# Ordering of the first layer norm against the first mixer-head projections, with a tidy-up where the FFN block combinations are built

A Trainium2 kernel in Tile, reviewed for correctness before it was run.

## The reference

~~~python
import math
import jax, jax.numpy as jnp
from jax import lax
import numpy as np
D_MODEL = 1024
BATCH = 1
SEQ = 1024
DEPTH = 1
DEC_BATCH = 8
DEC_SEQ = 4
PAST_LEN = 8192
PAGE_SIZE = 128
M_HEADS = 16
M_HEAD_DIM = 64
M_INNER = M_HEADS * M_HEAD_DIM
M_GROUPS = 4
M_STATE = 128
M_CONV = 4
M_CONV_DIM = M_INNER + 2 * M_GROUPS * M_STATE
M_CHUNK = 64
M_DT_MIN = 0.001
M_DT_MAX = 0.1
H_HEADS = 8
H_KEY = 128
H_VAL = 128
H_QK = H_HEADS * H_KEY
H_INNER = H_HEADS * H_VAL
H_CHUNK = 32
D_FF = 2816
ALPHA = (2.0 * DEPTH) ** 0.25
BETA = (8.0 * DEPTH) ** -0.25
EPS = 1e-5
F32 = jnp.float32
_IN_SIZES = (M_INNER, M_CONV_DIM, M_HEADS, H_QK, H_QK, H_INNER, H_INNER, D_MODEL, D_MODEL)
IN_COLS = sum(_IN_SIZES)
kernel_name = 'hybrid_ssd_hgrn2_macaron_deepnorm_step'
def _split_points():
    pts, acc = [], 0
    for s in _IN_SIZES[:-1]:
        acc += s
        pts.append(acc)
    return pts
def _tm(t):
    return jnp.moveaxis(t, 1, 0)
def _layer_norm(x, g, b):
    xf = x.astype(F32)
    mu = jnp.mean(xf, -1, keepdims=True)
    var = jnp.mean(jnp.square(xf - mu), -1, keepdims=True)
    return ((xf - mu) * lax.rsqrt(var + EPS) * g.astype(F32) + b.astype(F32)).astype(x.dtype)
def _swiglu(x, wg, wu, wd):
    return (jax.nn.silu(x @ wg) * (x @ wu)) @ wd
def _causal_conv(u, buf, w, b):
    length = u.shape[1]
    up = jnp.concatenate([buf.astype(u.dtype), u], axis=1)
    out = b + sum(up[:, k:k + length] * w[k] for k in range(M_CONV))
    return jax.nn.silu(out), up[:, length:]
def _gated_rmsnorm(y, z, w):
    g = y * jax.nn.silu(z.astype(F32))
    gg = g.reshape(g.shape[:-1] + (M_GROUPS, M_INNER // M_GROUPS))
    gg = gg * lax.rsqrt(jnp.mean(gg * gg, -1, keepdims=True) + EPS)
    return gg.reshape(g.shape) * w.astype(F32)
def _ssd(xh, dt, a, b_in, c_in, h0):
    bsz, length = xh.shape[:2]
    csz = math.gcd(length, M_CHUNK)
    nc = length // csz
    rep = M_HEADS // M_GROUPS
    x = xh.reshape(bsz, nc, csz, M_GROUPS, rep, M_HEAD_DIM)
    dt = dt.reshape(bsz, nc, csz, M_GROUPS, rep)
    bm = b_in.reshape(bsz, nc, csz, M_GROUPS, M_STATE)
    cm = c_in.reshape(bsz, nc, csz, M_GROUPS, M_STATE)
    a_cum = jnp.cumsum(dt * a.reshape(M_GROUPS, rep), axis=2)
    causal = jnp.tril(jnp.ones((csz, csz), dtype=bool))[:, :, None, None]
    seg = a_cum[:, :, :, None] - a_cum[:, :, None, :]
    decay = jnp.exp(jnp.where(causal, seg, -jnp.inf))
    cb = jnp.einsum('bctgn,bcsgn->bctsg', cm, bm)
    w_ts = cb[..., None] * decay * dt[:, :, None]
    y_intra = jnp.einsum('bctsgr,bcsgrp->bctgrp', w_ts, x)
    a_last = a_cum[:, :, -1]
    to_end = jnp.exp(a_last[:, :, None] - a_cum) * dt
    chunk_states = jnp.einsum('bcsgn,bcsgrp->bcgrpn', bm, x * to_end[..., None])
    def step(h, inp):
        dec, st, c_c, acum_c = inp
        y_c = jnp.einsum('btgn,bgrpn->btgrp', c_c, h) * jnp.exp(acum_c)[..., None]
        return dec[..., None, None] * h + st, y_c
    h_init = h0.reshape(bsz, M_GROUPS, rep, M_HEAD_DIM, M_STATE)
    h_fin, y_inter = lax.scan(step, h_init, (_tm(jnp.exp(a_last)), _tm(chunk_states), _tm(cm), _tm(a_cum)))
    y = y_intra + _tm(y_inter)
    return y.reshape(bsz, length, M_HEADS, M_HEAD_DIM), h_fin.reshape(bsz, M_HEADS, M_HEAD_DIM, M_STATE)
def _hgrn2(q, log_f, k, v, s0):
    bsz, length = q.shape[:2]
    csz = math.gcd(length, H_CHUNK)
    nc = length // csz
    shp_k = (bsz, nc, csz, H_HEADS, H_KEY)
    q = q.reshape(shp_k)
    log_f = log_f.reshape(shp_k)
    k = k.reshape(shp_k)
    v = v.reshape(bsz, nc, csz, H_HEADS, H_VAL)
    b_cum = jnp.cumsum(log_f, axis=2)
    qd = q * jnp.exp(b_cum)
    kd = k * jnp.exp(-b_cum)
    causal = jnp.tril(jnp.ones((csz, csz), dtype=bool))
    scores = jnp.where(causal, jnp.einsum('bcthk,bcshk->bchts', qd, kd), 0.0)
    y_intra = jnp.einsum('bchts,bcshv->bcthv', scores, v)
    b_last = b_cum[:, :, -1]
    k_end = k * jnp.exp(b_last[:, :, None] - b_cum)
    def step(s, inp):
        dec, ke_c, v_c, qd_c = inp
        y_c = jnp.einsum('bthk,bhkv->bthv', qd_c, s)
        s_new = dec[..., None] * s + jnp.einsum('bshk,bshv->bhkv', ke_c, v_c)
        return s_new, y_c
    s_fin, y_inter = lax.scan(step, s0, (_tm(jnp.exp(b_last)), _tm(k_end), _tm(v), _tm(qd)))
    y = y_intra + _tm(y_inter)
    return y.reshape(bsz, length, H_HEADS, H_VAL), s_fin
def _layer(x, conv_buf, ssm_h, hgrn_s, lb, w):
    (f1_wg, f1_wu, f1_wd, ln1_g, ln1_b, w_in, conv_w, conv_b, dt_bias, a_log, d_skip, m_norm_w, w_m_out,
     h_norm_w, w_h_out, w_o, ln2_g, ln2_b, f2_wg, f2_wu, f2_wd, ln3_g, ln3_b) = w
    dtype = x.dtype
    bsz, length, _ = x.shape
    x = _layer_norm(ALPHA * x + 0.5 * _swiglu(x, f1_wg, f1_wu, f1_wd), ln1_g, ln1_b)
    proj = x @ w_in
    z, xbc, dt_raw, q, f_raw, i_in, og, gate_m, gate_h = jnp.split(proj, _split_points(), axis=-1)
    xbc, new_conv = _causal_conv(xbc, conv_buf, conv_w, conv_b)
    xm, b_in, c_in = jnp.split(xbc.astype(F32), [M_INNER, M_INNER + M_GROUPS * M_STATE], axis=-1)
    xm = xm.reshape(bsz, length, M_HEADS, M_HEAD_DIM)
    dt = jax.nn.softplus(dt_raw.astype(F32) + dt_bias.astype(F32))
    a = -jnp.exp(a_log.astype(F32))
    y_ssd, new_h = _ssd(xm, dt, a, b_in.reshape(bsz, length, M_GROUPS, M_STATE),
                        c_in.reshape(bsz, length, M_GROUPS, M_STATE), ssm_h.astype(F32))
    y_m = y_ssd + d_skip.astype(F32)[:, None] * xm
    y_m = _gated_rmsnorm(y_m.reshape(bsz, length, M_INNER), z, m_norm_w).astype(dtype) @ w_m_out
    fr = f_raw.astype(F32)
    log_f = jnp.log(lb + (1.0 - lb) * jax.nn.sigmoid(fr))
    k = (1.0 - lb) * jax.nn.sigmoid(-fr)
    o, new_s = _hgrn2(q.astype(F32).reshape(bsz, length, H_HEADS, H_KEY),
                      log_f.reshape(bsz, length, H_HEADS, H_KEY),
                      k.reshape(bsz, length, H_HEADS, H_KEY),
                      i_in.astype(F32).reshape(bsz, length, H_HEADS, H_VAL), hgrn_s.astype(F32))
    o = o * lax.rsqrt(jnp.mean(o * o, -1, keepdims=True) + EPS)
    o = o.reshape(bsz, length, H_INNER) * h_norm_w.astype(F32) * jax.nn.silu(og.astype(F32))
    y_h = o.astype(dtype) @ w_h_out
    mix = jax.nn.sigmoid(gate_m) * y_m + jax.nn.sigmoid(gate_h) * y_h
    x = _layer_norm(ALPHA * x + mix @ w_o, ln2_g, ln2_b)
    x = _layer_norm(ALPHA * x + 0.5 * _swiglu(x, f2_wg, f2_wu, f2_wd), ln3_g, ln3_b)
    return x, new_conv.astype(conv_buf.dtype), new_h.astype(ssm_h.dtype), new_s.astype(hgrn_s.dtype)
def setup_inputs(seed: int = 0) -> dict:
    key = jax.random.key(seed)
    ks = iter(jax.random.split(key, 48))
    def nrm(shape, scale):
        return scale * jax.random.normal(next(ks), shape, F32)
    L = DEPTH
    dt0 = jnp.exp(jax.random.uniform(next(ks), (L, M_HEADS), F32, math.log(M_DT_MIN), math.log(M_DT_MAX)))
    dt_bias = dt0 + jnp.log(-jnp.expm1(-dt0))
    a_log = jnp.log(jax.random.uniform(next(ks), (L, M_HEADS), F32, 1.0, 16.0))
    return {
        'x_prompt': nrm((BATCH, SEQ, D_MODEL), 1.0),
        'x_sample': nrm((DEC_BATCH, DEC_SEQ, D_MODEL), 1.0),
        'state_conv': nrm((L, DEC_BATCH, M_CONV - 1, M_CONV_DIM), 1.0),
        'state_ssm': nrm((L, DEC_BATCH, M_HEADS, M_HEAD_DIM, M_STATE), 0.3),
        'state_hgrn': nrm((L, DEC_BATCH, H_HEADS, H_KEY, H_VAL), 0.3),
        'ffn1_w_gate': nrm((L, D_MODEL, D_FF), D_MODEL ** -0.5),
        'ffn1_w_up': nrm((L, D_MODEL, D_FF), D_MODEL ** -0.5),
        'ffn1_w_down': nrm((L, D_FF, D_MODEL), BETA * D_FF ** -0.5),
        'ln1_g': 1.0 + nrm((L, D_MODEL), 0.02),
        'ln1_b': nrm((L, D_MODEL), 0.01),
        'w_in': nrm((L, D_MODEL, IN_COLS), D_MODEL ** -0.5),
        'conv_w': nrm((L, M_CONV, M_CONV_DIM), M_CONV ** -0.5),
        'conv_b': nrm((L, M_CONV_DIM), 0.01),
        'dt_bias': dt_bias,
        'a_log': a_log,
        'd_skip': 1.0 + nrm((L, M_HEADS), 0.1),
        'm_norm_w': 1.0 + nrm((L, M_INNER), 0.02),
        'w_m_out': nrm((L, M_INNER, D_MODEL), BETA * M_INNER ** -0.5),
        'hgrn_lb_param': nrm((L + 1, H_QK), 0.1),
        'h_norm_w': 1.0 + nrm((L, H_INNER), 0.02),
        'w_h_out': nrm((L, H_INNER, D_MODEL), BETA * H_INNER ** -0.5),
        'w_o': nrm((L, D_MODEL, D_MODEL), BETA * D_MODEL ** -0.5),
        'ln2_g': 1.0 + nrm((L, D_MODEL), 0.02),
        'ln2_b': nrm((L, D_MODEL), 0.01),
        'ffn2_w_gate': nrm((L, D_MODEL, D_FF), D_MODEL ** -0.5),
        'ffn2_w_up': nrm((L, D_MODEL, D_FF), D_MODEL ** -0.5),
        'ffn2_w_down': nrm((L, D_FF, D_MODEL), BETA * D_FF ** -0.5),
        'ln3_g': 1.0 + nrm((L, D_MODEL), 0.02),
        'ln3_b': nrm((L, D_MODEL), 0.01),
    }
def reference(x_prompt, x_sample, state_conv, state_ssm, state_hgrn,
              ffn1_w_gate, ffn1_w_up, ffn1_w_down, ln1_g, ln1_b, w_in, conv_w, conv_b, dt_bias, a_log,
              d_skip, m_norm_w, w_m_out, hgrn_lb_param, h_norm_w, w_h_out, w_o, ln2_g, ln2_b,
              ffn2_w_gate, ffn2_w_up, ffn2_w_down, ln3_g, ln3_b):
    lb_all = jnp.cumsum(jax.nn.softmax(hgrn_lb_param.astype(F32), axis=0), axis=0)
    bp = x_prompt.shape[0]
    xp, xs = x_prompt, x_sample
    conv_p, ssm_p, hg_p, conv_s, ssm_s, hg_s = [], [], [], [], [], []
    for l in range(DEPTH):
        w = (ffn1_w_gate[l], ffn1_w_up[l], ffn1_w_down[l], ln1_g[l], ln1_b[l], w_in[l], conv_w[l], conv_b[l],
             dt_bias[l], a_log[l], d_skip[l], m_norm_w[l], w_m_out[l], h_norm_w[l], w_h_out[l], w_o[l],
             ln2_g[l], ln2_b[l], ffn2_w_gate[l], ffn2_w_up[l], ffn2_w_down[l], ln3_g[l], ln3_b[l])
        lb = lb_all[l]
        zc = jnp.zeros((bp, M_CONV - 1, M_CONV_DIM), state_conv.dtype)
        zh = jnp.zeros((bp, M_HEADS, M_HEAD_DIM, M_STATE), state_ssm.dtype)
        zs = jnp.zeros((bp, H_HEADS, H_KEY, H_VAL), state_hgrn.dtype)
        xp, cp, sp, hp = _layer(xp, zc, zh, zs, lb, w)
        xs, cs, ss, hs = _layer(xs, state_conv[l], state_ssm[l], state_hgrn[l], lb, w)
        conv_p.append(cp); ssm_p.append(sp); hg_p.append(hp)
        conv_s.append(cs); ssm_s.append(ss); hg_s.append(hs)
    return (xp, xs, jnp.stack(conv_p), jnp.stack(ssm_p), jnp.stack(hg_p),
            jnp.stack(conv_s), jnp.stack(ssm_s), jnp.stack(hg_s))
_first_inputs = setup_inputs
def setup_inputs(seed=0):
    import zlib
    import numpy as np
    out = dict(_first_inputs(seed))
    spreads = {}
    factors = {'conv_b': 2.884,
     'd_skip': 8.0,
     'm_norm_w': 8.0,
     'h_norm_w': 8.0,
     'ln2_g': 2.797,
     'ln2_b': 5.752,
     'ln3_g': 3.118,
     'ln3_b': 5.478}
    for name, (base, spread) in spreads.items():
        noise = np.random.default_rng([zlib.crc32(name.encode()), seed]).standard_normal(out[name].shape)
        drawn = base * np.exp(spread * noise) if base else spread * noise
        out[name] = __import__('jax').numpy.asarray(drawn.astype(out[name].dtype))
    for name, factor in factors.items():
        out[name] = (out[name] * factor).astype(out[name].dtype)
    return out
_narrow_inputs = setup_inputs
def setup_inputs(seed=0):
    out = dict(_narrow_inputs(seed))
    wider = {'m_norm_w': 4.23, 'h_norm_w': 6.83, 'ln3_g': 3.5, 'ln3_b': 3.51}
    for name, times in wider.items():
        mean = out[name].mean()
        out[name] = (mean + times * (out[name] - mean)).astype(out[name].dtype)
    return out
_drawn_inputs = setup_inputs
def setup_inputs(seed=0):
    import zlib
    import numpy as np
    out = dict(_drawn_inputs(seed))
    spreads = {}
    factors = {}
    for name, (base, spread) in spreads.items():
        noise = np.random.default_rng([zlib.crc32(name.encode()), seed]).standard_normal(out[name].shape)
        drawn = base * np.exp(spread * noise) if base else spread * noise
        out[name] = __import__('jax').numpy.asarray(drawn.astype(out[name].dtype))
    for name, factor in factors.items():
        out[name] = (out[name] * factor).astype(out[name].dtype)
    return out
~~~

## The kernel before

This version read memory that it had not written, or went out of bounds:

~~~text
RuntimeError: Attempt to read data for sbuf tensor xh0_7885 (id: 1014) accessed memory that's potentially conflicting with
  - hl_6734 (line 97, 
~~~

Parts that the change does not touch are left out, as marked.

~~~python
from collections import deque
from contextlib import ExitStack
import numpy as np
import concourse.bacc as bacc
import concourse.bass as bass
import concourse.tile as tile
from concourse import mybir
from concourse.bass_utils import run_bass_kernel_spmd
F32 = mybir.dt.float32
F32R = mybir.dt.float32r
U32 = mybir.dt.uint32
I32 = mybir.dt.int32
AF = mybir.ActivationFunctionType
ALU = mybir.AluOpType
P = 128
T = 1056
NT = 1024
CH = [(0, 384), (384, 384), (768, 288)]
BLKS = [[0, 1, 2], [3, 4, 5], [6, 7, 8]]
SG = [(0, 3), (3, 3), (6, 2)]
DFF_T = 22
NI = 264
FIRST = (1, 2, 6, 5, 7, 3, 4)
STEADY = (1, 6, 2, 5, 7, 3, 4)
COMBO = {1: "11", 2: "21", 3: "22", 4: "t4", 5: "t1", 6: "t2", 7: "t3"}
AHEAD = 4
ALPHA = 2.0 ** 0.25
EPS = 1e-5
Z0, X0, DT0, Q0, F0, V0, OG0, GM0, GH0 = 0, 1024, 3072, 3088, 4112, 5136, 6160, 7184, 8208
C_ID, C_TRI, C_ONE, C_MEAN, C_BD, C_SM, C_SB, C_SEL, C_SC, C_MK, C_END = 0, 128, 256, 384, 512, 640, 768, 896, 904, 1576, 1832
N_GATE_H, N_GATE_S = 4, 1
B_HGRN, B_SSD = 6.0, 7.7
# ... lines 33 to 55 left out
def body(tc, I, O):
    nc = tc.nc
    V, A, G, PE = nc.vector, nc.scalar, nc.gpsimd, nc.tensor
    dma = nc.sync.dma_start
    with ExitStack() as ctx:
        def pool(name, bufs=1, stack=ctx, **k):
            return stack.enter_context(tc.tile_pool(name=name, bufs=bufs, reuse_waits="tile", **k))
# ... lines 63 to 76 left out
        cst = const.tile([P, C_SC], F32, name="cst")
# ... lines 78 to 88 left out
        identr = const.tile([P, P], F32R, name="identr")
        A.copy(identr, ident)
        vt = const.tile([P, 144], F32, name="vt")
        vh = const.tile([P, 144], F32, name="vh")
        RES = []
        def residual_tiles(rp):
            RES[:] = [rp.tile([P, 8, w], F32, name=f"res{c}") for c, (_, w) in enumerate(CH)]
        def wide(name, dt=F32R):
            return act_pool.tile([P, T], dt, name=name, tag="a")
        XH, XL = [], []
# ... lines 99 to 102 left out
        def bank(mixer=False, both=False):
            if "aux" in banks:
                return banks["aux"].tile([P, 512], F32, name="px", tag="px")
# ... lines 106 to 108 left out
            if mixer:
                return banks["mixps"].tile([P, 512], F32, name="pm", tag="pm")
            return banks["dense"].tile([P, 512], F32, name="pd", tag="pd")
# ... lines 112 to 116 left out
        def load_half(srcs):
            w = raw_pool.tile([P, 544], F32, name="wraw", tag="wraw")
# ... lines 119 to 128 left out
        def split_half(w):
            n = w.shape[1]
            h = wgt_pool.tile([P, 544], F32R, name="wh", tag="wh")
            l = wgt_pool.tile([P, 544], F32R, name="wl", tag="wl")
# ... lines 133 to 135 left out
            wr = w.rearrange("(k p) f -> p k f", p=P)
            return [load_half([(wr[:, 4 * i:4 * i + 4, col:col + P], 0, P)]) for i in range(2)]
        def split_cols(raws):
            hs = [split_half(r) for r in raws]
            return lambda k: tuple(t[:, (k % 4) * P:(k % 4 + 1) * P] for t in hs[k // 4])
        def col_unit(w, col):
            return split_cols(load_cols(w, col))
        def row_halves(w, t):
            return [split_half(load_half([(w[t * P:(t + 1) * P, 512 * i:512 * i + 512], 0, 512)])) for i in range(2)]
        def row_unit(w, t):
            hs = row_halves(w, t)
            return lambda m: tuple(x[:, (m % 4) * P:(m % 4 + 1) * P] for x in hs[m // 4])
        def acc3(ps, wgt, mov, first, last):
            PE.matmul(ps, lhsT=wgt[0], rhs=mov[0], start=first, stop=False)
            PE.matmul(ps, lhsT=wgt[0], rhs=mov[1], start=False, stop=False)
            PE.matmul(ps, lhsT=wgt[1], rhs=mov[0], start=False, stop=last)
        def project(ps, unit, c):
            w = CH[c][1]
            for k in range(8):
                acc3(ps[:, 0:w], unit(k), xcols(c, k), k == 0, k == 7)
        def spans(c):
            return [(0, P), (P, P), (2 * P, CH[c][1] - 2 * P)]
        def token_sums(ps, srcs, col, c):
            for i, (off, n) in enumerate(spans(c)):
                for k, src in enumerate(srcs):
                    PE.matmul(ps[:n, i:i + 1], lhsT=src[:, off:off + n], rhs=col, start=k == 0, stop=k == len(srcs) - 1)
        def small(n):
            return tiny.tile([P, 4], F32, name=n, tag="tiny")
        def affine_sums(ps, c, a, b):
            v = small("v")
            if c == 2:
                G.memset(v, 1.0)
                V.tensor_scalar(v[:, 0:2], ps[:, 0:2], a, b, op0=ALU.mult, op1=ALU.add)
                V.tensor_scalar(v[:32, 2:3], ps[:32, 2:3], a, b, op0=ALU.mult, op1=ALU.add)
            else:
                V.tensor_scalar(v[:, 0:3], ps[:, 0:3], a, b, op0=ALU.mult, op1=ALU.add)
            return v[:, 0:3]
        def rsqrt(v):
            n, w = v.shape
            y, t = small("y")[:n, 0:w], small("t")[:n, 0:w]
            V.tensor_scalar(y.bitcast(I32), v.bitcast(I32), -0.5, 1597463007.0, op0=ALU.mult, op1=ALU.add)
            for _ in range(3):
                V.tensor_tensor(t, y, y, op=ALU.mult)
                V.scalar_tensor_tensor(t, t, -0.5, v, op0=ALU.mult, op1=ALU.mult)
                V.scalar_tensor_tensor(y, t, 1.5, y, op0=ALU.add, op1=ALU.mult)
            return y
        def spread(ps, y, c):
            for i, (off, n) in enumerate(spans(c)):
                transpose(ps[:, off:off + n], y[:n, i:i + 1].to_broadcast([n, P]), ident[:n, :n])
        queue = deque()
        def tick(cost):
            if queue:
                queue[0][0] -= cost
            while queue and queue[0][0] <= 0:
                queue.popleft()[1]()
        def flush():
            while queue:
                queue.popleft()[1]()
        def add_feature(lp, sums, c, m):
            w = CH[c][1]
            if m == 0:
                sums[c] = lp.tile([P, 384], F32, name="tot", tag="tot", bufs=3)[:, 0:w]
            elif m == 1:
                G.tensor_tensor(sums[c], RES[c][:, 0, :], RES[c][:, 1, :], op=ALU.add)
            else:
                G.tensor_tensor(sums[c], sums[c], RES[c][:, m, :], op=ALU.add)
        def layer_norm(c, lp, tot, g, b, eps, residual, costs):
            w = CH[c][1]
            r = RES[c]
            st = {}
            def center():
                ps = bank(both=True)
                PE.matmul(ps[:, 0:w], lhsT=omean, rhs=tot, start=True, stop=True)
                odd = lp.tile([P, 384], F32, name="odd", tag="tot", bufs=3)[:, 0:w]
                for k in range(8):
                    V.tensor_tensor(r[:, k, :], r[:, k, :], ps[:, 0:w], op=ALU.subtract)
                    d = (tot, odd)[k % 2]
                    q = d if k < 2 else lp.tile([P, 384], F32, name="sq", tag="sq", bufs=3)[:, 0:w]
                    A.activation(q, r[:, k, :], AF.Square)
                    if k >= 2:
                        (V, G)[k % 2].tensor_tensor(d, d, q, op=ALU.add)
                st["sq"] = [tot, odd]
            def stats():
                ps = bank(both=True)
                token_sums(ps, st["sq"], mean_col, c)
                st["r"] = rsqrt(affine_sums(ps, c, 1.0, eps))
            def output():
                ps = bank(both=True)
                spread(ps, st["r"], c)
                for k in range(8):
                    rk, gk, bk = r[:, k, :], vt[:, g + k:g + k + 1], vt[:, b + k:b + k + 1]
                    V.scalar_tensor_tensor(rk, rk, gk, ps[:, 0:w], op0=ALU.mult, op1=ALU.mult)
                    if residual is not None:
                        A.activation(rk, rk, AF.Identity, bias=bk)
                        if k % 4 == 3:
                            o = CH[c][0]
                            dma(residual[:, k - 3:k + 1, o:o + w], r[:, k - 3:k + 1, :])
                        continue
                    hi, lo = xcols(c, k)
                    if k % 4 == 0:
                        A.activation(hi, rk, AF.Identity, bias=bk)
                        V.scalar_tensor_tensor(lo, rk, bk, hi.bitcast(F32), op0=ALU.add, op1=ALU.subtract)
                    else:
                        A.activation(rk, rk, AF.Identity, bias=bk)
                        A.copy(hi, rk)
                        G.tensor_tensor(lo, rk, hi.bitcast(F32), op=ALU.subtract)
            for cost, fn in zip(costs, (center, stats, output)):
                queue.append([cost, fn])
        TAIL = 4
        HEAD0 = [("f", 0), ("q", 0), ("f", 1), ("q", 1), ("og", 0), ("og", 1), ("f", 2), ("q", 2), ("og", 2)]
        LN1_COST = [(3, 9, 6), (3, 9, 6), (3, 9, 6)]
        LN2_COST = [(3, 6, 6), (5, 10, 6), (1, 7, 3)]
        hidd = dram.tile([P, DFF_T, T], F32, name="hidd")
        xd = [dram.tile([P, 8, T], F32, name=f"xd{i}") for i in range(2)]
        def combo_tiles(alloc):
            return {COMBO[m]: (alloc(f"ch{m}"), alloc(f"cl{m}")) for m in STEADY}
        def act_combos():
            x = combo_tiles(lambda n: act_pool.tile([P, 4, NI], F32R, name=n, tag="a"))
            pair = [act_pool.tile([P, 2, 2, NI], F32, name=f"blk{i}", tag="a") for i in range(2)]
            return x, pair
        def build_combos(x, src, tmp, r):
            ks = slice(2 * r, 2 * r + 2)
            b11, b12, b21, b22 = src
            d1, d3, d2, d4 = tmp
            def half(n, v):
                def go():
                    hi, lo = x[n]
                    split(hi[:, ks, :], lo[:, ks, :], v)
                return go
            def diff(eng, d, a, b):
                return lambda: eng.tensor_tensor(d, a, b, op=ALU.subtract)
            return [half("11", b11), half("21", b21), diff(V, d1, b12, b11), diff(G, d3, b22, b12), half("22", b22),
                    diff(V, d2, b22, d1), half("t2", d2), half("t1", d1), half("t3", d3), diff(V, d4, b21, d2), half("t4", d4)]
        def reload_combos(x, pair, store, i):
            def loads(r):
                def go():
                    for kp in range(2):
                        for s in range(2):
                            o = (2 * i + s) * NI
                            dma(pair[kp][:, s], store[:, 4 * kp + 2 * r:4 * kp + 2 * r + 2, o:o + NI])
                return go
            src = [pair[0][:, 0], pair[0][:, 1], pair[1][:, 0], pair[1][:, 1]]
            out = []
            for r in range(2):
                out += [loads(r)] + build_combos(x, src, src, r)
            return out
        def up_phase(evp, wg, wu, XC, steps, between):
            prods = [(s, m) for s, st in enumerate(steps) for m in (FIRST if s == 0 else STEADY)]
            W = [dict() for _ in steps]
            views = [w.rearrange("(k p) f -> p k f", p=P) for w in (wg, wu)]
            sil, acc = {}, {}
            def quarter(s, kp, ph):
                if (kp, ph) not in W[s]:
                    kind, t, _ = steps[s]
                    col = (t + ph) * P
                    W[s][kp, ph] = load_half([(views[kind][:, 4 * kp:4 * kp + 4, col:col + P], 0, P)])
                return W[s][kp, ph]
            def add(s, n, a, b, op):
                t = W[s][n] = evp.tile([P, 512], F32, name="ws", tag="ws", bufs=4)
                G.tensor_tensor(t, a, b, op=op)
            def sums(s, m):
# ... lines 297 to 310 left out
            def advance(n):
                for i, (fn, d) in enumerate(((loads, AHEAD + 6), (sums, AHEAD + 2), (halves, AHEAD))):
                    while at[i] < min(n + d, len(prods)):
                        fn(*prods[at[i]])
                        at[i] += 1
            def part(n):
                return evp.tile([P, 2, NI], F32, name=n, tag="part", bufs=4)
            def result(s, ph, tau, base, ps, ins):
                kind, t, _ = steps[s]
                ni = len(ins)
                if kind == 0:
                    g = sil[t, ph, tau, ins[0]] = evp.tile([P, 2, NI], F32, name="sil", tag="sil", bufs=5)
# ... lines 323 to 328 left out
                else:
                    h = evp.tile([P, 2, NI], F32, name="hid", tag="hid", bufs=4)[:, 0:ni]
# ... lines 331 to 338 left out
            for n, (s, m) in enumerate(prods):
# ... lines 340 to 342 left out
                if m in (1, 6, 5, 7):
                    acc[m] = banks["su"].tile([P, 2, 512], F32, name="ps", tag="ps")
# ... lines 345 to 375 left out
        STEPS = [(k, t, (i,)) for i, ts in ((0, (0, 2)), (1, (0, 2))) for t in ts for k in range(2)]
        STEPS += [(k, t, (0, 1)) for t in range(4, DFF_T, 2) for k in range(2)]
        def run_jobs(jobs, n):
            for _ in range(min(n, len(jobs))):
                jobs.popleft()()
        hid = {}
        def load_hid(hst, f, alloc):
            hh, hl = hid[f] = alloc("hh"), alloc("hl")
            for i in range(2):
                h = slice(528 * i, 528 * i + 528)
                t = hst.tile([P, 528], F32, name="hst", tag="hst", bufs=3)
# ... lines 387 to 427 left out
        pre, place = {}, {}
        def keep(key, c, ps, dst, scratch):
            w = CH[c][1]
            place[key + (c,)] = n_long[0] % 22
            t = pre[key + (c,)] = dst()
            if key[0] == "q":
                A.copy(t[:, 0:w], ps)
            elif key[0] == "f":
                A.activation(t[:, 0:w], ps, AF.Tanh, scale=-0.5)
            else:
# ... lines 438 to 441 left out
        def early_slot():
            n_long[0] += 1
            return early_pool.tile([P, 384], F32, name="e", tag="e", bufs=9)
        open_banks(True)
        xc0, pair = act_combos()
        with ExitStack() as st:
            evp = pool("ev1", 1, stack=st)
            x32_stack = st.enter_context(ExitStack())
            x32_pool = pool("x32", side="right", stack=x32_stack)
            X32 = [x32_pool.tile([P, 8, 2 * NI], F32, name=f"x32{i}") for i in range(2)]
            turn = [0]
            def load_block(b, q):
                n = 128 if b < 8 else 32
                src = I["x_prompt"][b * P:(b + 1) * P, :] if b < 8 else I["x_sample"]
                xt = raw_pool.tile([P, 544], F32, name="xt", tag="wraw")
                dma(xt[:n, 0:512], src[:, 512 * q:512 * q + 512])
                ps = bank()
                for f in range(4):
                    transpose(ps[:, f * n:(f + 1) * n], xt[:n, f * P:(f + 1) * P], ident[:n, :n])
                pv = ps[:, 0:4 * n].rearrange("p (f t) -> p f t", f=4)
                for i in range(2):
                    lo, hi = max(b * P, 528 * i), min(b * P + n, 528 * i + 528)
                    if lo < hi:
                        turn[0] += 1
                        d, s = X32[i][:, 4 * q:4 * q + 4, lo - 528 * i:hi - 528 * i], pv[:, :, lo - b * P:hi - b * P]
                        if turn[0] % 2:
                            A.copy(d, s)
                        else:
                            V.tensor_copy(d, s)
            def store_x(i, q):
                dma(xd[0][:, 4 * q:4 * q + 4, 528 * i:528 * i + 528], X32[i][:, 4 * q:4 * q + 4, :])
            def load_rows():
                rows = evp.tile([P, 256], F32, name="rows", tag="part", bufs=4)
                for i, (nm, nr) in enumerate([("ln1_g", 8), ("ln1_b", 8), ("ln2_g", 8), ("ln2_b", 8), ("conv_b", 16),
                                              ("m_norm_w", 8), ("h_norm_w", 8), ("hgrn_lb_param", 16)]):
                    o = [0, 8, 16, 24, 32, 48, 56, 64][i]
                    dma(rows[o:o + nr, 0:P], I[nm])
                dma(rows[0:64, P:2 * P], I["conv_w"])
                ps = bank(both=True)
                transpose(ps[:, 0:80], rows[0:80, 0:P], ident[:80, :80])
                transpose(ps[:, 80:144], rows[0:64, P:2 * P], ident[:64, :64])
                A.copy(vt, ps[:, 0:144])
                V.tensor_scalar(vh, vt, 0.5, None, op0=ALU.mult)
            for bs in ((0, 1, 2), (3, 4)):
                for q in range(2):
                    for b in bs:
                        load_block(b, q)
            def block_views(i, r):
                return [X32[i][:, 4 * kp + 2 * r:4 * kp + 2 * r + 2, s * NI:(s + 1) * NI] for kp in range(2) for s in range(2)]
            tmp = [pair[0][:, 0], pair[0][:, 1], pair[1][:, 0], pair[1][:, 1]]
            for a, b in zip(build_combos(xc0, block_views(0, 0), tmp, 0), build_combos(xc0, block_views(0, 1), tmp, 1)):
                pass
            first = [build_combos(xc0, block_views(0, r), tmp, r) for r in range(2)]
            for fns in (first[0][0:2], first[1][0:2], first[0][2:], first[1][2:]):
                for fn in fns:
                    fn()
            jobs = deque()
            jobs.extend([lambda q=q: store_x(0, q) for q in range(2)])
            jobs.append(lambda: dma(cst[:, P:C_SC], I["consts"][:, P:C_SC]))
            for b in range(5, 9):
                jobs.extend([lambda b=b, q=q: load_block(b, q) for q in range(2)])
            jobs.extend([lambda q=q: store_x(1, q) for q in range(2)])
            jobs.append(load_rows)
            xc1 = {}
            def open_second():
                x32_stack.close()
                p1 = pool("c1a", 1, side="right", stack=st)
                xc1.update(combo_tiles(lambda n: p1.tile([P, 4, NI], F32R, name=n)))
                jobs.extend(reload_combos(xc1, pair, xd[0], 1))
            jobs.append(open_second)
            up_phase(evp, I["ffn1_w_gate"], I["ffn1_w_up"], [xc0, xc1], STEPS, lambda n, ni: run_jobs(jobs, 2))
        early_pool = pool("early", 1, stack=early)
        open_banks(False)
        with ExitStack() as st:
            residual_tiles(pool("res1", side="right", stack=st))
            hst = pool("hst1", side="right", stack=st)
            wd = I["ffn1_w_down"]
            us = down_start(hst, wd)
            load_res(xd[0])
            lp = pool("ln1", 2, side="right", stack=st)
            tp = pool("tail1", 1, side="right", stack=st)
            down_main(hst, wd, us)
            tail = tuple(range(DFF_T - TAIL, DFF_T))
            for f in tail:
                load_hid(hst, f, lambda n: tp.tile([P, T], F32R, name=n, tag="th", bufs=2 * TAIL))
            XH[:] = [wide(f"xh{k}") for k in range(8)]
            XL[:] = [wide(f"xl{k}") for k in range(8)]
            sums = {}
            for c in range(3):
                for half in range(2):
                    down_half(tail, [row_half(wd, f, half) for f in tail], half, [c], lambda c, m: add_feature(lp, sums, c, m))
                layer_norm(c, lp, sums[c], LN1G, LN1B, 4 * EPS, None, LN1_COST[c])
            units = {}
            for key, c in HEAD0:
                if c == 2:
                    flush()
                if key not in units:
                    units[key] = col_unit(I["w_in"], {"f": F0, "q": Q0, "og": OG0}[key])
                ps = bank(both=True)[:, 0:CH[c][1]]
                project(ps, units[key], c)
                keep((key, 0), c, ps, early_slot, lambda: lp.tile([P, 384], F32, name="sq", tag="sq", bufs=3))
                tick(CH[c][1] * 0.0102)
        acumd = dram.tile([144, P], F32, name="acumd")
        yhd = dram.tile([P, 8, T], F32, name="yhd")
        ymd = dram.tile([P, 8, T], F32, name="ymd")
        gates = [dram.tile([P, 8, T], F32, name=f"gate{i}") for i in range(2)]
        win = I["w_in"].rearrange("(k p) f -> p k f", p=P)
        long_pool = pool("long", 1, stack=early)
        with ExitStack() as st:
            wp = pool("mixw", 1, side="right", stack=st)
            cp = pool("mixc", 1, side="right", stack=st)
            def slot(n):
                return wp.tile([P, 384], F32, name=n, tag="w", bufs=16)
            def long_slot():
                if n_long[0] % 22 < 9:
                    return early_slot()
                n_long[0] += 1
                return long_pool.tile([P, 384], F32, name="p", tag="p", bufs=13)
            jobs, done, later = deque(), set(), []
            state = {"credit": 0.0, "tick": 0}
            def add_job(tag, load, prep, parts):
                jobs.append([tag, load, prep, deque(parts), None, None])
            def load(i):
                if i < len(jobs) and jobs[i][4] is None:
                    jobs[i][4] = jobs[i][1]()
            def prepare(i):
                load(i)
                if i < len(jobs) and jobs[i][5] is None:
                    jobs[i][5] = (jobs[i][2](jobs[i][4]),)
            def run_part():
                prepare(0)
                load(1)
                tag, _, _, parts, _, unit = jobs[0]
                cost, fn = parts.popleft()
                fn(unit[0])
                prepare(1)
                load(2)
                if not parts:
                    jobs.popleft()
                    done.add(tag)
                return cost
            def until(tag):
                while tag not in done:
                    state["credit"] -= run_part()
            def after(n, fn):
                later.append((state["tick"] + n, fn))
            def stage(budget, extra=()):
                state["tick"] += 1
                while True:
                    due = [x for x in later if x[0] <= state["tick"]]
                    if not due:
                        break
                    for x in due:
                        later.remove(x)
                    for x in due:
                        x[1]()
                for fn in extra:
                    fn()
                state["credit"] = max(min(state["credit"] + budget, budget), 0.1)
                while state["credit"] > 0 and jobs:
                    state["credit"] -= run_part()
            def proj_part(c, fn):
                def part(unit):
                    ps = bank()[:, 0:CH[c][1]]
                    project(ps, unit, c)
                    fn(c, ps)
                return CH[c][1] * 0.0102, part
            def add_proj(tag, col, fn):
                add_job(tag, lambda: load_cols(I["w_in"], col), split_cols, [proj_part(c, fn) for c in range(3)])
            def add_gate(i, m):
                def fn(c, ps):
                    o, w = CH[c]
                    s = slot("gate")[:, 0:w]
                    A.activation(s, ps, AF.Tanh, scale=0.5)
                    dma(gates[i][:, m, o:o + w], s)
                add_proj(("gate", i, m), (GM0, GH0)[i] + m * P, fn)
            def kept(key):
                return lambda c, ps: keep(key, c, ps, long_slot, lambda: slot("th"))
            def add_group(g):
                for ft in (2 * g, 2 * g + 1, 8 + g, 12 + g):
# ... lines 622 to 624 left out
            dtr = cp.tile([P, 9, 16], F32, name="dtr")
            dt = cp.tile([P, 9, 16], F32, name="dt")
            acum = cp.tile([P, 9, 16], F32, name="acum")
            te = cp.tile([P, 9, 16], F32, name="te")
            dec = cp.tile([P, 8, 16], F32, name="dec")
            dsk = cp.tile([P, 8], F32, name="dsk")
            brow = cp.tile([P, 32], F32, name="brow")
# ... lines 632 to 635 left out
            cst_ = cp.tile([P, 16, 24], F32, name="convst")
            ncv = cp.tile([P, 16, 27], F32, name="ncv")
            conv_prev = {}
            def conv_part(ft):
                def fn(c, ps):
                    U = cp.tile([P, 388], F32, name="U", tag="U", bufs=2)
# ... lines 642 to 677 left out
                    pre[("x", ft, c)] = xs
                return fn
            with ExitStack() as st2:
                hp = pool("hgrn", 1, side="right", stack=st2)
                scanm = hp.tile([P, 672], F32, name="scanm")
                dma(scanm, I["consts"][:, C_SC:C_MK])
                mask8 = hp.tile([P, 8, 32], F32, name="mask8")
                dma(mask8.rearrange("p b t -> p (b t)"), I["consts"][:, C_MK:C_END])
                G.memset(dtr[:, 8, :], 0.0)
                lb = hp.tile([P, 8], F32, name="lb")
                omh = hp.tile([P, 8], F32, name="omh")
                sl = hp.tile([P, 8], F32, name="sl")
                bl = hp.tile([P, 8], F32, name="bl")
                e = hp.tile([P, 24], F32, name="lbe")
# ... lines 692 to 701 left out
                sT = [hp.tile([P, P], F32, name=f"sT{i}") for i in range(3)]
                sTs = hp.tile([32, 32], F32, name="sTs")
# ... lines 704 to 706 left out
                def add_v(j):
# ... lines 708 to 717 left out
                    def part(b):
                        def fn(hs):
                            c, off = block_offset(b)
                            m = 32 if b == 8 else P
                            if b % 3 == 0:
                                vtile[j, c] = hp.tile([P, 3, 256], F32, name="v", tag="v", bufs=5)
# ... lines 724 to 728 left out
                            if b == 8:
                                v3 = vstack[j] = hp.tile([96, 256], F32R, name="v3", tag="v3", bufs=2)
# ... lines 731 to 733 left out
                            if j == 0:
                                V.tensor_copy(dtr[:m, b, :], ps[:m, 256:272])
                        return 2.6, fn
                    add_job(("v", j), load_v, lambda rs: [split_half(r) for r in rs], [part(b) for b in range(9)])
                def add_head(h):
                    for key, base in (("f", F0), ("q", Q0), ("og", OG0)):
                        add_proj((key, h), base + h * P, kept((key, h)))
                    if h % 2 == 0:
                        add_v(h // 2)
                lft, hst, S = {}, {}, {}
                def head_start(h):
                    for key in ("f", "q", "og"):
                        if h:
                            until((key, h))
                    for c in range(3):
                        w = CH[c][1]
# ... lines 750 to 753 left out
                def chunk_start(h, c):
# ... lines 755 to 763 left out
                    ex = hp.tile([P, 32], F32, name="ex", tag="ex", bufs=3)
# ... lines 765 to 815 left out
                def head_block(h, b):
                    c, off = block_offset(b)
                    w = CH[c][1]
                    if b % 3 == 0:
                        hst[h, c, "o"] = slot("o").rearrange("p (i v) -> p i v", v=P)
                        ss = hst[h, c, "ss"] = hp.tile([P, 4], F32, name="ss", tag="ss", bufs=3)
# ... lines 822 to 829 left out
                    def evacuate(ps):
                        junk = hp.tile([P, P], F32, name="junk", tag="junk", bufs=1)
                        A.activation(junk[:n], ps[:n, 0:P], AF.Square, accum_out=ss[:n, b % 3:b % 3 + 1])
                        A.copy(o[:n, b % 3, :], ps[:n, 0:P])
                    def prompt_block():
# ... lines 835 to 841 left out
                        kt = hp.tile([P, P], F32, name="kt", tag="kt", bufs=3)
                        V.tensor_copy(kt, p1[:, 2 * P:3 * P])
                        def second():
# ... lines 845 to 849 left out
                            Sn = hp.tile([P, P], F32, name="S", tag="S", bufs=3)
# ... lines 851 to 859 left out
                    def sample_block():
                        k3 = hp.tile([P, 96], F32R, name="k3", tag="k3", bufs=1)
                        A.copy(k3[:, 0:64].rearrange("p (a t) -> p a t", t=32), ke[:, bs].unsqueeze(1).to_broadcast([P, 2, 32]))
                        V.tensor_tensor(k3[:, 64:96], ke[:, bs], k3[:, 0:32].bitcast(F32), op=ALU.subtract)
                        qm = hp.tile([P, 8, 32], F32, name="qm", tag="qm", bufs=1)
# ... lines 865 to 870 left out
                        def first():
# ... lines 872 to 875 left out
                            kt = hp.tile([96, P], F32R, name="kt3", tag="kt3", bufs=1)
# ... lines 877 to 886 left out
                        def update(kt, b0, m, s0):
                            vx = wp.tile([P, 384], F32R, name="vx", tag="w", bufs=16)[0:96, 0:m * P].rearrange("p (b v) -> p b v", v=P)
# ... lines 889 to 899 left out
                    def norm():
# ... lines 901 to 908 left out
                        def second():
# ... lines 910 to 912 left out
                            y = slot("y")[:, 0:w]
                            V.scalar_tensor_tensor(y, ps[:, 0:w], vh[:, HNW + h:HNW + h + 1], pre["og", h, c][:, 0:w],
                                                   op0=ALU.mult, op1=ALU.mult)
                            dma(yhd[:, h, CH[c][0]:CH[c][0] + w], y)
# ... lines 917 to 924 left out
                def dt_prep():
                    abr = cp.tile([P, 16], F32, name="abr")
# ... lines 927 to 986 left out
                for h in range(1, 8):
                    add_head(h)
                    if h <= N_GATE_H:
                        add_gate(*gate_list.popleft())
                add_group(0)
                for h in range(8):
# ... lines 993 to 1010 left out
            with ExitStack() as st2:
                sp = pool("ssd", 1, side="right", stack=st2)
                def block(shape, n, bufs=2):
                    return sp.tile([P] + shape, F32, name=n, tag=n, bufs=bufs)
# ... lines 1015 to 1031 left out
                def group_block(g, b):
# ... lines 1033 to 1058 left out
                    else:
                        x3 = sp.tile([96, 256], F32R, name="x3", tag="x3", bufs=1)
                        B3 = sp.tile([96, P], F32R, name="B3", tag="B3", bufs=1)
# ... lines 1062 to 1115 left out
                    def sample(b0, n, j, shared):
                        if j == 0:
                            bx = wp.tile([P, 384], F32R, name="bx", tag="w", bufs=16)[0:96, 0:n * P].rearrange("p (b v) -> p b v", v=P)
# ... lines 1119 to 1132 left out
                        def second():
# ... lines 1134 to 1138 left out
                            g0 = 4 * b0
                            tmp = block([3, 4], "ytmp")[:, 0:n, :]
                            V.tensor_tensor(tmp, p4[:, 0:4 * n].rearrange("p (b t) -> p b t", t=4),
                                            erb[:, j, g0:g0 + 4 * n].rearrange("p (b t) -> p b t", t=4), op=ALU.mult)
                            yd = ys[j][:, 256 + 4 * b0:256 + 4 * (b0 + n)].rearrange("p (b t) -> p b t", t=4)
                            V.tensor_tensor(yd, yd, tmp, op=ALU.add)
                            p5 = bank(True)
                            PE.matmul(p5[:, 0:n * P], lhsT=x3[:, j * P:(j + 1) * P], rhs=bx.rearrange("p b v -> p (b v)"),
# ... lines 1147 to 1195 left out
                for g in range(1, 4):
                    add_group(g)
                    for _ in range(N_GATE_S):
                        add_gate(*gate_list.popleft())
                while gate_list:
                    add_gate(*gate_list.popleft())
                decay_start(0, 0)
                for g in range(4):
# ... lines 1204 to 1217 left out
                for _ in range(10):
                    stage(B_SSD)
                while jobs:
                    run_part()
        early.close()
        with ExitStack() as st:
# ... lines 1224 to 1226 left out
            with ExitStack() as st2:
# ... lines 1228 to 1232 left out
                def op_slot():
                    while True:
                        t = op.tile([P, 384], F32R, name="op", tag="op")
                        n_op[0] += 1
                        if n_op[0] - 1 not in late:
                            return t
                def operand(src, w, half=False):
# ... lines 1240 to 1247 left out
                def branch(c, i, yd, wname):
                    o, w = CH[c]
                    mov = []
                    for k in range(8):
                        t = yin_pool.tile([P, 384], F32, name="yin", tag="yin")[:, 0:w]
                        dma(t, yd[:, k, o:o + w])
                        mov.append(operand(t, w))
                    for m in range(8):
                        g = gp.tile([P, 384], F32, name="gin", tag="gin")[:, 0:w]
# ... lines 1257 to 1270 left out
                def mix_out(c):
# ... lines 1272 to 1276 left out
                    if c == 2:
                        flush()
                        combos.extend(act_combos())
                        jobs.extend(reload_combos(combos[0], combos[1], xd[1], 0))
# ... lines 1281 to 1297 left out
                run_jobs(jobs, len(jobs))
            xc0, pair = combos
            open_banks(True)
            ev_stack = st.enter_context(ExitStack())
            evp = pool("ev2", 1, stack=ev_stack)
            xc1, jobs, opened = {}, deque(), []
            def between(n, ni):
                tick(ni * 1.43)
                if n == 13:
                    flush()
                    res2_stack.close()
                    p1 = pool("c1b", 1, side="right", stack=ev_stack)
                    xc1.update(combo_tiles(lambda n: p1.tile([P, 4, NI], F32R, name=n)))
                    jobs.extend(reload_combos(xc1, pair, xd[1], 1))
                run_jobs(jobs, 2)
            up_phase(evp, I["ffn2_w_gate"], I["ffn2_w_up"], [xc0, xc1], STEPS, between)
            ev_stack.close()
            open_banks(False)
# ... lines 1316 to 1322 left out
            gb = fp.tile([P, 2, 1024], F32, name="gb", tag="gb", bufs=1)
            dma(gb[:, 0, :], I["ln3_g"].partition_broadcast(P))
            dma(gb[:, 1, :], I["ln3_b"].partition_broadcast(P))
            def finish(c, terms):
                for b in BLKS[c]:
                    n, off = 32 if b == 8 else 128, block_offset(b)[1]
                    cols = slice(CH[c][0] + off, CH[c][0] + off + n)
                    y = fp.tile([P, 1024], F32, name="yout", tag="yout", bufs=3)
                    stt = tiny.tile([P, 16], F32, name="stt", tag="stt", bufs=3)
# ... lines 1332 to 1366 left out
            for f in tail:
                us = []
                for q in range(2):
                    h = wt.tile([P, 512], F32R, name="th", tag="th", bufs=2 * TAIL)
                    l = wt.tile([P, 512], F32R, name="tl", tag="tl", bufs=2 * TAIL)
# ... lines 1372 to 1376 left out
_OUT = {
# ... lines 1378 to 1399 left out
def kernel(**inputs):
    nc = bacc.Bacc("TRN2", target_bir_lowering=False, num_devices=1)
    arrays = host_arrays(inputs)
    I = {k: nc.dram_tensor(f"in_{k}", v.shape, mybir.dt.from_np(v.dtype), kind="ExternalInput").ap()
         for k, v in arrays.items()}
    O = {k: nc.dram_tensor(f"out_{k}", s, F32, kind="ExternalOutput").ap() for k, (s, _) in _OUT.items()}
# ... lines 1406 to 1410 left out
~~~

## The change

Layer norm 1 runs as three queued pieces per token chunk, interleaved with the last down-projection work and the first head's projections. The change records each chunk whose `output()` piece has been emitted in a set named `normed`, and makes a projection of chunk `c` drain the queue until that chunk is there. `HEAD0` is reordered chunk by chunk, and the `LN1_COST` budgets are cut so that the pieces normally arrive in time. A loop in the FFN set-up that built closures and dropped them is deleted.

~~~diff
--- before.py
+++ after.py
@@ -182,8 +182,9 @@
         def spread(ps, y, c):
             for i, (off, n) in enumerate(spans(c)):
                 transpose(ps[:, off:off + n], y[:n, i:i + 1].to_broadcast([n, P]), ident[:n, :n])
         queue = deque()
+        normed = set()
         def tick(cost):
             if queue:
                 queue[0][0] -= cost
             while queue and queue[0][0] <= 0:
@@ -238,13 +239,17 @@
                     else:
                         A.activation(rk, rk, AF.Identity, bias=bk)
                         A.copy(hi, rk)
                         G.tensor_tensor(lo, rk, hi.bitcast(F32), op=ALU.subtract)
-            for cost, fn in zip(costs, (center, stats, output)):
+            normed.discard(c)
+            def finished():
+                output()
+                normed.add(c)
+            for cost, fn in zip(costs, (center, stats, finished)):
                 queue.append([cost, fn])
         TAIL = 4
-        HEAD0 = [("f", 0), ("q", 0), ("f", 1), ("q", 1), ("og", 0), ("og", 1), ("f", 2), ("q", 2), ("og", 2)]
-        LN1_COST = [(3, 9, 6), (3, 9, 6), (3, 9, 6)]
+        HEAD0 = [(key, c) for c in range(3) for key in ("f", "q", "og")]
+        LN1_COST = [(2, 6, 4), (2, 6, 4), (2, 7, 5)]
         LN2_COST = [(3, 6, 6), (5, 10, 6), (1, 7, 3)]
         hidd = dram.tile([P, DFF_T, T], F32, name="hidd")
         xd = [dram.tile([P, 8, T], F32, name=f"xd{i}") for i in range(2)]
         def combo_tiles(alloc):
@@ -488,10 +493,8 @@
                         load_block(b, q)
             def block_views(i, r):
                 return [X32[i][:, 4 * kp + 2 * r:4 * kp + 2 * r + 2, s * NI:(s + 1) * NI] for kp in range(2) for s in range(2)]
             tmp = [pair[0][:, 0], pair[0][:, 1], pair[1][:, 0], pair[1][:, 1]]
-            for a, b in zip(build_combos(xc0, block_views(0, 0), tmp, 0), build_combos(xc0, block_views(0, 1), tmp, 1)):
-                pass
             first = [build_combos(xc0, block_views(0, r), tmp, r) for r in range(2)]
             for fns in (first[0][0:2], first[1][0:2], first[0][2:], first[1][2:]):
                 for fn in fns:
                     fn()
@@ -532,10 +535,10 @@
                     down_half(tail, [row_half(wd, f, half) for f in tail], half, [c], lambda c, m: add_feature(lp, sums, c, m))
                 layer_norm(c, lp, sums[c], LN1G, LN1B, 4 * EPS, None, LN1_COST[c])
             units = {}
             for key, c in HEAD0:
-                if c == 2:
-                    flush()
+                while c not in normed:
+                    queue.popleft()[1]()
                 if key not in units:
                     units[key] = col_unit(I["w_in"], {"f": F0, "q": Q0, "og": OG0}[key])
                 ps = bank(both=True)[:, 0:CH[c][1]]
                 project(ps, units[key], c)
~~~

## The check

The check is the build for the chip, then a run in the instruction-level simulator with its race detector on. The run must end, and the outputs must be finite and agree with the reference within bounds. The ways it can end:

A. it passes
B. a data race: two accesses to the same memory (SBUF, PSUM or DRAM) that nothing orders, a PSUM bank conflict among them
C. a semaphore race: a wait that different increments can meet, or an increment or clear that is not ordered with a wait and can change what the wait sees
D. deadlock or hang: instructions wait on each other for ever, whether the build finds the cycle, the simulator stops, or the run times out
E. NaN or inf turns up in an output or on the way
F. wrong values: finite, but they differ from the reference by more than the check allows
G. a read of memory that was never written or still holds another tile's data, or an access out of bounds
H. the build refuses the kernel: no space, an operand or instruction that the hardware rules do not allow, or a check of the builder such as low-precision accumulation
I. the chip stops the program with an error

## The review, before the run

**The reported fault.** `project` reads `xcols(c, k)`, which only `output()` of chunk `c` writes. The `down_half` tick costs are hidden. Assuming about 1.96 per feature at width 384 and 1.47 at width 288, the old budgets left `output(1)` unemitted when `("f", 1)` was projected. The chunk-1 columns of `xh0` then still belonged to an `hl` tile, which matches the message.

The new `while c not in normed: queue.popleft()[1]()` closes this:
- The queue is FIFO and `layer_norm` has been called for all three chunks before the `HEAD0` loop.
- `finished` adds `c` right after `output()`, so the pop cannot meet an empty queue.
- `normed.discard(c)` runs when the pieces are queued, before any of them runs.
- Chunk 2's `finished` is the last entry, so the queue is empty after it, as `flush()` used to leave it.

**Slots.**
- Tag `tot` has three slots, for `sums[c]` and `odd`. Smaller budgets bring `stats(0)` earlier, so `sums[0]` and its `odd` are freed before `sums[2]` and the second `odd` need room. Under the same assumption `stats(0)` falls near m=5 of chunk 1. Safe.
- Tag `sq`: the `og` scratch mixes with `center`'s squares. All are short-lived. Safe.
- Weights: three units, six `wh` and six `wl` tiles, live to the end of `HEAD0`. The old order also used `f` and `q` after `og` was made, and that version built.
- Tag `e`: nine keeps for nine slots, as before. Only the indices in `place` for head 0 move.
- Tag `a`: sixteen XH/XL tiles reuse the slots of `hh`/`hl`, whose readers are earlier PE matmuls.

**The deleted loop.** `build_combos` only returns closures, so nothing was emitted there. Safe.

**`build_combos` called in place.** This is the least trusted place. The function unpacks `b11, b12, b21, b22 = src` and `d1, d3, d2, d4 = tmp`. For the first FFN1 block, `src` is X32 and `tmp` is the `pair` tiles, so nothing overlaps.

`reload_combos` calls `build_combos(x, src, src, r)`. The storage then coincides as follows:
- `d1` is on `b11`.
- `d3` is on `b12`.
- `d2` is on `b21`.
- `d4` is on `b22`.

The closures run in list order:
1. `half("11", b11)` and `half("21", b21)` read their sources while they are intact.
2. `d1 = b12 - b11` is correct, and `b11` is finished with.
3. `d3 = b22 - b12` is correct, and `b12` is finished with.
4. `half("22", b22)` is correct.
5. `diff(V, d2, b22, d1)` writes `pair[1][:, 0]`, which destroys `b21`.
6. `diff(V, d4, b21, d2)` then subtracts `pair[1][:, 0]` from itself, so `t4` is exactly zero.

Dependency tracking keeps this order faithfully, so there is no race, no unwritten read and no NaN. The value is simply wrong.

`COMBO[4]` is `"t4"`, one of seven products of a Strassen-Winograd scheme: T1 = B12-B11, T2 = B22-T1, T3 = B22-B12, T4 = B21-T2. Losing it spoils one output quadrant, the second feature tile of each pair over the first 264 columns of the block.

For inputs of unit size T4 has a spread of about 2. Over K=512 the missing product is about 1.4, against a true pre-activation spread of about 1.

FFN1 uses `reload_combos` for block 1, so tokens 528–791 are wrong and the recurrences carry that into the prompt states. FFN2 uses it for both blocks, so tokens 0–263 are spoiled too. No rounding bound covers an error of that size. Storing `d2` over `b22` and `d4` over `b21` would be correct.

The earlier run stopped in `HEAD0`, so no output comparison had exposed this. The change leaves the function alone.

**Numerics elsewhere.** The layer norm arithmetic is unchanged, and three Newton steps for rsqrt are enough.

Chances: A 7%, B 2%, C 1%, D 4%, E 1%, F 79%, G 4%, H 2%, I 0%.

Forecast: F.

## The result

The version gave wrong values.

~~~text
output 0 (1, 1024, 1024): relative error 4.540e-01 (under 2e-2 is asked for); farthest at (0, 765, 654): 9.76269245147705 for -0.7501309514045715
output 1 (8, 4, 1024): relative error 3.038e-06 (under 2e-2 is asked for); farthest at (6, 2, 16): -4.962348937988281 for -4.9622802734375
output 2 (1, 1, 3, 2048): relative error 3.733e-07 (under 2e-2 is asked for); farthest at (0, 0, 1, 139): -1.648873209953308 for -1.6488749980926514
output 3 (1, 1, 16, 64, 128): relative error 1.729e-02 (under 2e-2 is asked for); farthest at (0, 0, 1, 12, 10): 0.09405721724033356 for 0.12089784443378448
output 4 (1, 1, 8, 128, 128): relative error 6.197e-06 (under 2e-2 is asked for); farthest at (0, 0, 4, 66, 22): -1.6626516580581665 for -1.662680745124817
output 5 (1, 8, 3, 2048): relative error 4.726e-07 (under 2e-2 is asked for); farthest at (0, 3, 2, 1265): 3.9953677654266357 for 3.9953646659851074
output 6 (1, 8, 16, 64, 128): relative error 1.511e-06 (under 2e-2 is asked for); farthest at (0, 7, 8, 15, 29): 2.0719692707061768 for 2.0719971656799316
output 7 (1, 8, 8, 128, 128): relative error 6.034e-06 (under 2e-2 is asked for); farthest at (0, 7, 6, 106, 4): -1.6038334369659424 for -1.6038670539855957
~~~

## The repair

A later version passed the same check. Against the failing version:

~~~diff
--- before.py
+++ after.py
@@ -255,19 +255,19 @@
         def combo_tiles(alloc):
             return {COMBO[m]: (alloc(f"ch{m}"), alloc(f"cl{m}")) for m in STEADY}
         def act_combos():
             x = combo_tiles(lambda n: act_pool.tile([P, 4, NI], F32R, name=n, tag="a"))
             pair = [act_pool.tile([P, 2, 2, NI], F32, name=f"blk{i}", tag="a") for i in range(2)]
             return x, pair
         def build_combos(x, src, tmp, r):
             ks = slice(2 * r, 2 * r + 2)
             b11, b12, b21, b22 = src
-            d1, d3, d2, d4 = tmp
+            d1, d3, d4, d2 = tmp
             def half(n, v):
                 def go():
                     hi, lo = x[n]
                     split(hi[:, ks, :], lo[:, ks, :], v)
                 return go
             def diff(eng, d, a, b):
                 return lambda: eng.tensor_tensor(d, a, b, op=ALU.subtract)
             return [half("11", b11), half("21", b21), diff(V, d1, b12, b11), diff(G, d3, b22, b12), half("22", b22),
                     diff(V, d2, b22, d1), half("t2", d2), half("t1", d1), half("t3", d3), diff(V, d4, b21, d2), half("t4", d4)]
~~~

## Why

**The fault.** It lies in `build_combos`, which this change does not touch. The function names its scratch with `d1, d3, d2, d4 = tmp`, and `reload_combos` calls it in place: `build_combos(x, src, src, r)`. There `d1` is the storage of `b11`, `d3` of `b12`, `d2` of `b21` and `d4` of `b22`.

The closures run in list order.
1. `half("11", b11)` and `half("21", b21)` read intact sources.
2. `diff(V, d1, b12, b11)` and `diff(G, d3, b22, b12)` overwrite `b11` and `b12`, which have no later reader.
3. `half("22", b22)` reads an intact source.
4. `diff(V, d2, b22, d1)` overwrites `b21`, which still has a reader.
5. `diff(V, d4, b21, d2)` then subtracts one buffer from itself, so `t4` is zero.

Everything is written before it is read and all accesses are ordered, so only the comparison can object.

**From zero to the message.** `b21` holds the second half of the features (`kp` 1) for the first 264 tokens of a block (`s` 0). In the Strassen-Winograd scheme that the differences form, T4 = B21 - T2 enters one output quadrant only: the second feature tile for those first 264 columns. The combining lines are left out; the outputs agree as far as the token columns go, and do not show the feature tile.

- FFN1 builds block 0 from `X32` with separate scratch, so it is right. Block 1 comes from `reload_combos`, which spoils tokens 528–791.
- FFN2 reloads both blocks, which spoils 0–263 and 528–791.
- The worst element of output 0 is at token 765, inside 528–791.
- The sample rows sit at columns 1024–1055, in the second half of block 1, and output 1 is right to 3.038e-06.
- Output 2 is the convolution state of tokens 1021–1023, in that same half, and it is right to 3.733e-07.
- Output 4 is right to 6.197e-06. Its keep factor is near 0.75 per token, and 232 tokens after 791 erase the damage.
- Output 3 is off by 1.729e-02. Some state-space heads decay slowly enough to hold part of the error; it stays just under the limit.

**The repair.** Its only line is `d1, d3, d4, d2 = tmp`. Now `d2` lands on `b22`, whose readers (`d3`, `half("22", b22)` and the `d2` subtraction itself) come no later than the overwrite. `d4` lands on `b21`, which is intact when `b21 - d2` reads it and has no later reader. `t1`, `t2` and `t3` still read undisturbed buffers. This cures the arithmetic. For the first FFN1 block the line merely swaps two scratch areas.

**What has nothing to do with it.** The repair leaves `normed`, `finished`, `HEAD0`, `LN1_COST` and the deleted loop of unused closures as they were. The earlier read conflict did not return, which fits the `while c not in normed` drain. Three things changed together there, so no run separates them.

**Not settled.** The messages do not show tokens 0–263 separately, nor how 4.540e-01 divides between FFN1 and FFN2. The errors of the repaired version are not shown.

## On a chip

Yes: a chip would give the same wrong output, because a correctly ordered subtraction of a finite buffer from itself is zero on any hardware, and such a subtraction raises no error. This rests on the code alone; no chip run is shown.

## The review in hindsight

The review named the cause and the letter. The deciding step was to write down which source each scratch name shares storage with when `tmp` is `src`, and then walk the closure list until a destroyed buffer was read again: `diff(V, d4, b21, d2)`. It also gave the remedy that the later version uses, `d2` over `b22` and `d4` over `b21`, and the token range that contains the worst element. Looking beyond the changed lines was what made this possible.

One claim was too broad: "the recurrences carry that into the prompt states". Output 4 shows no trace of the error (6.197e-06, like its sample counterpart), and output 3 stayed within the limit at 1.729e-02. Only output 0 failed. Working out the decay over the 232 tokens after 791 would have told the two states apart: a keep factor near 0.75 per token forgets completely, while the slow state-space heads do not.

The review also did not say that the sample rows lie in the untouched half of block 1, which the column ranges already showed.

## What to carry to other kernels

When a helper takes separate source and scratch lists and one caller passes the same list for both, write out which name sits on which storage and check that each overwrite comes no earlier than the last read of the old value. Do this for every caller: here the first FFN1 block, with separate scratch, was right while the in-place reloads were not. Ordering checks do not see a perfectly ordered self-overwrite. When a change clears an early stop, re-read the untouched code as well, since its values may never have been compared.
